# A change to a kernel

A Trainium2 kernel in Tile for eight cores. Each change is traced through the code before it is run; then its result is given, and at the end why.

## The inputs

From the reference program:

~~~python
D_MODEL = 1024
BATCH = 1
SEQ = 512
DEPTH = 1
PLE_DIM = 256
SB_HEADS = 8
SB_HEAD_DIM = 64
SB_BLOCK = 128
RET_HEADS = 8
RET_QK_DIM = 64
RET_V_DIM = 128
RET_CHUNK = 128
ROPE_BASE = 10000.0
D_FF = 2816
CONV_WIDTH = 3
EPS = 1e-6
SB_W = SB_HEADS * SB_HEAD_DIM
RET_QK_W = RET_HEADS * RET_QK_DIM
RET_V_W = RET_HEADS * RET_V_DIM
IN_SPLITS = (SB_W, SB_W, SB_W, RET_QK_W, RET_QK_W, RET_V_W, RET_V_W, D_MODEL, D_MODEL)
D_IN = SB_W * 3 + RET_QK_W * 2 + RET_V_W * 2 + D_MODEL * 2
kernel_name = "hybrid_stickbreak_retention_convglu_ple"
_drawn_inputs = setup_float32
def setup_float32(seed: int = 0) -> dict:
    key = jax.random.key(0)
    ks = jax.random.split(key, 20)
    def nrm(k, shape, fan_in):
        return jax.random.normal(k, shape, jnp.float32) * (fan_in ** -0.5)
    def gain(k, shape):
        return 1.0 + 0.1 * jax.random.normal(k, shape, jnp.float32)
    L = DEPTH
    return {
        "x": jax.random.normal(ks[0], (BATCH, SEQ, D_MODEL), jnp.float32),
        "p": jax.random.normal(ks[1], (DEPTH, BATCH, SEQ, PLE_DIM), jnp.float32),
        "g_mix": gain(ks[2], (L, D_MODEL)),
        "w_in": nrm(ks[3], (L, D_MODEL, D_IN), D_MODEL),
        "sb_q_gain": gain(ks[4], (L, SB_HEADS, SB_HEAD_DIM)),
        "sb_k_gain": gain(ks[5], (L, SB_HEADS, SB_HEAD_DIM)),
        "ret_norm_gain": gain(ks[6], (L, RET_HEADS, RET_V_DIM)),
        "w_branch_sb": nrm(ks[7], (L, SB_W, D_MODEL), SB_W),
        "w_branch_ret": nrm(ks[8], (L, RET_V_W, D_MODEL), RET_V_W),
        "w_out": nrm(ks[9], (L, D_MODEL, D_MODEL), D_MODEL),
        "g_ffn": gain(ks[10], (L, D_MODEL)),
        "w_up": nrm(ks[11], (L, D_MODEL, 2 * D_FF), D_MODEL),
        "conv_w": nrm(ks[12], (L, CONV_WIDTH, D_FF), CONV_WIDTH),
        "conv_b": 0.02 * jax.random.normal(ks[13], (L, D_FF), jnp.float32),
        "w_down": nrm(ks[14], (L, D_FF, D_MODEL), D_FF),
        "g_ple": gain(ks[15], (L, D_MODEL)),
        "w_ple_gate": nrm(ks[16], (L, D_MODEL, D_MODEL), D_MODEL),
        "w_ple_proj": nrm(ks[17], (L, PLE_DIM, D_MODEL), PLE_DIM),
    }
def setup_float32(seed=0):
    import zlib
    import numpy as np
    out = dict(_drawn_inputs(seed))
    spreads = {}
    factors = {'sb_q_gain': 3.773, 'sb_k_gain': 3.613, 'conv_b': 6.035, 'g_ple': 3.797}
    for name, (base, spread) in spreads.items():
        noise = np.random.default_rng([zlib.crc32(name.encode()), seed]).standard_normal(out[name].shape)
        drawn = base * np.exp(spread * noise) if base else spread * noise
        out[name] = __import__('jax').numpy.asarray(drawn.astype(out[name].dtype))
    for name, factor in factors.items():
        out[name] = (out[name] * factor).astype(out[name].dtype)
    return out
def setup_inputs():
    return {k: jnp.asarray(v).astype(jnp.bfloat16) for k, v in setup_float32(0).items()}
~~~

## The kernel

This version passes the check below.

~~~python
import contextlib
import numpy as np
import ml_dtypes
from concourse import mybir
import concourse.bass as bass
from concourse.libnrt import PhysicalAddress, get_dma_mask_from_physical, logical_to_physical_core_id
G = [list(range(8))]
AF = mybir.ActivationFunctionType
OP = mybir.AluOpType
BF = mybir.dt.bfloat16
F32 = mybir.dt.float32
I32 = mybir.dt.int32
EPS = 1e-6
def input_shard_spec():
    return {}
def _rot():
    half = 32
    inv = 10000.0 ** (-np.arange(half) * 2.0 / 64)
    t = np.arange(512)
    ang = (t[None, :].astype(np.float32) * inv[:, None].astype(np.float32)).astype(np.float64)
    cos, sin = np.cos(ang), np.sin(ang)
    tab = np.zeros((8, 128, 2, 512))
    for h in range(8):
        lg = np.log1p(-np.exp2(-5.0 - h))
        gq = np.exp((t - 256.0) * lg)
        gk = np.exp(-(t - 256.0) * lg) * 0.125
        for o, g in ((0, gq), (64, gk)):
            tab[h, o:o + 32, 0] = cos * g
            tab[h, o + 32:o + 64, 0] = cos * g
            tab[h, o:o + 32, 1] = sin * g
            tab[h, o + 32:o + 64, 1] = -sin * g
    return tab.reshape(8 * 128, 1024).astype(ml_dtypes.bfloat16)
def kernel(tc, ins, outs):
    nc = tc.nc
    out = outs[0]
    pid = nc.partition_id()
    r_dram = nc.inline_tensor(_rot(), name="k_rot")
    x = ins["x"][0]
    wi = ins["w_in"][0].rearrange("(k p) c -> p k c", p=128)
    ds = bass.ds
    ENG = mybir.EngineType
    with tc.sbuf_pool(name="sb", bufs=1) as P, tc.sbuf_pool(name="wk", bufs=1) as W, tc.psum_pool(
        name="ps", bufs=1
    ) as PS, tc.manual_schedule(engines={ENG.PE, ENG.Activation, ENG.DVE, ENG.Pool, ENG.SP}):
        def psum(n, bank, shape=(128, 512), dt=F32):
            return PS.tile(list(shape), dt, name=n, tag=f"bank{bank}")
        def after(dma, inst):
            tc.add_manual_dep(
                dma.ins, inst.ins.name,
                mybir.DependencyInfo(mybir.DependencyClass.Sync, mybir.DependencyReason.DATA),
                reason="load order",
            )
        r_gt = P.tile([128, 8, 2, 64], BF, name="r_gt")
        r_yr = P.tile([128, 8, 64], BF, name="r_yr")
        r_ys = P.tile([128, 9, 64], BF, name="r_ys")
        NP = 4
        r_h = [P.tile([128, 8, 2, 64], BF, name=f"r_h{a}") for a in range(NP)]
        r_rs = P.tile([128, 8, 64], F32, name="r_rs")
        r_a = [P.tile([128, 4, 32], BF, name="r_a")]
        r_d = [P.tile([128, 8, 4, 32], BF, name=f"r_d{i}") for i in range(3)]
        r_o = P.tile([128, 2, 8, 256], BF, name="r_o")
        r_tk = [P.tile([128, 8, 2], BF, name=f"r_tk{i}") for i in range(1)]
        sda = [P.tile([128, 8, 4, 32], BF, name=f"sda{i}") for i in range(4)]
        shared = [r_gt, r_yr, r_ys, *r_h, r_rs, *r_tk, *r_a, *r_d, r_o]
        with contextlib.ExitStack() as stack:
            nsem = [0]
            def send(o, s, wait=None, **kw):
                i = nsem[0]
                cc = ccs[0]
                inc = cc.remote_dma_broadcast_einops(o, s, remote_sem=cc.sems[i], **kw)
                if wait is not None:
                    cc.wait_inc(cc.sems[i], inc, acquire=[wait])
                    nsem[0] += 1
                return inc
            gmr = P.tile([8, 128], BF, name="gmr")
            vec = P.tile([18, 128], BF, name="vec")
            cvb = P.tile([4, 352], BF, name="cvb")
            nc.scalar.preload_act_table_set("natural_log_exp_and_others")
            nc.scalar.dma_start(out=gmr[:], in_=ins["g_mix"][0].rearrange("(a b) -> a b", b=128))
            xt = P.tile([128, 4, 1024], BF, name="xt", tag="xt")
            for i in range(4):
                nc.sync.dma_start(out=xt[:, i, :], in_=x[i * 128:(i + 1) * 128, :])
            wqk = P.tile([128, 8, 128], BF, name="wqk")
            nc.sync.dma_start(out=wqk[:, :, 0:64], in_=wi[:, :, ds(pid * 64, 64)])
            nc.sync.dma_start(out=wqk[:, :, 64:128], in_=wi[:, :, ds(pid * 64 + 512, 64)])
            wqr = P.tile([128, 8, 128], BF, name="wqr")
            nc.sync.dma_start(out=wqr[:, :, 0:64], in_=wi[:, :, ds(pid * 64 + 1536, 64)])
            nc.sync.dma_start(out=wqr[:, :, 64:128], in_=wi[:, :, ds(pid * 64 + 2048, 64)])
            wv = P.tile([128, 8, 192], BF, name="wv")
            nc.sync.dma_start(out=wv[:, :, 64:192], in_=wi[:, :, ds(pid * 128 + 2560, 128)])
            nc.sync.dma_start(out=wv[:, :, 0:64], in_=wi[:, :, ds(pid * 64 + 1024, 64)])
            rot = P.tile([128, 2, 512], BF, name="rot")
            nc.sync.dma_start(out=rot[:].rearrange("p a b -> p (a b)"), in_=r_dram[ds(pid * 128, 128), :])
            wg = P.tile([128, 8, 128], BF, name="wg")
            nc.sync.dma_start(out=wg[:], in_=wi[:, :, ds(pid * 128 + 3584, 128)])
            xm = P.tile([64, 1024], BF, name="xm")
            nc.sync.dma_start(out=xm[:], in_=x[ds(pid * 64, 64), :])
            pm = P.tile([64, 256], BF, name="pm")
            nc.sync.dma_start(out=pm[:], in_=ins["p"][0, 0][ds(pid * 64, 64), :])
            wgt = P.tile([128, 8, 256], BF, name="wgt")
            nc.sync.dma_start(out=wgt[:], in_=wi[:, :, ds(pid * 256 + 4608, 256)])
            wbr = P.tile([128, 8, 1024], BF, name="wbr", tag="wbr")
            br = ins["w_branch_ret"][0].rearrange("(k p) c -> p k c", p=128)
            for i in range(4):
                nc.sync.dma_start(out=wbr[:, i * 2:i * 2 + 2, :], in_=br[:, i * 2:i * 2 + 2, :])
            wbs = P.tile([128, 4, 1024], BF, name="wbs", tag="wbs")
            bs = ins["w_branch_sb"][0].rearrange("(k p) c -> p k c", p=128)
            for i in range(2):
                nc.sync.dma_start(out=wbs[:, i * 2:i * 2 + 2, :], in_=bs[:, i * 2:i * 2 + 2, :])
            wo = P.tile([128, 8, 1024], BF, name="wo")
            wo_d = ins["w_out"][0].rearrange("(k p) c -> p k c", p=128)
            def oload(i):
                return nc.sync.dma_start(out=wo[:, :, i * 256:i * 256 + 256], in_=wo_d[:, :, i * 256:i * 256 + 256])
            for i in range(2):
                oload(i)
            zt = P.tile([128, 512], BF, name="zt")
            nc.vector.memset(zt[:], 0.0)
            eps = P.tile([128, 1], F32, name="eps")
            nc.vector.memset(eps[:], EPS)
            mhalf = P.tile([128, 1], F32, name="mhalf")
            nc.vector.memset(mhalf[:], -0.5)
            mhalf = P.tile([128, 1], F32, name="mhalf")
            nc.vector.memset(mhalf[:], -0.5)
            ident = P.tile([128, 128], BF, name="ident")
            def select(t, val, op, fill, sg=1):
                nc.gpsimd.memset(t[:], val)
                nc.gpsimd.affine_select(
                    out=t[:], in_=t[:], compare_op=op, fill=fill, base=0, pattern=[[-sg, 128]], channel_multiplier=sg,
                )
            def const(n):
                return P.tile([128, 128], BF, name=n)
            select(ident, 1.0, OP.is_equal, 0.0)
            nc.gpsimd.dma_start(out=vec[16:17, 0:64], in_=ins["sb_q_gain"][0][ds(pid, 1), :])
            nc.gpsimd.dma_start(out=vec[16:17, 64:128], in_=ins["sb_k_gain"][0][ds(pid, 1), :])
            nc.gpsimd.dma_start(out=vec[17:18, :], in_=ins["ret_norm_gain"][0][ds(pid, 1), :])
            nc.gpsimd.dma_start(out=vec[0:8, :], in_=ins["g_ffn"][0].rearrange("(a b) -> a b", b=128))
            nc.gpsimd.dma_start(out=vec[8:16, :], in_=ins["g_ple"][0].rearrange("(a b) -> a b", b=128))
            c_blk, c_mneg, c_tri, c_nid, c_cm, c_perm = [const("c" + n) for n in ("blk", "mneg", "tri", "nid", "cm", "perm")]
            c_none, c_o128, c_o1024 = [const("c" + n) for n in ("none", "o128", "o1024")]
            nc.vector.memset(c_blk[:], 0.0)
            nc.vector.memset(c_blk[0:64, 0:64], 1.0 / 64)
            nc.vector.memset(c_blk[64:128, 64:128], 1.0 / 64)
            nc.vector.memset(c_none[:], -1.0)
            nc.vector.memset(c_o128[:], 1.0 / 128)
            nc.vector.memset(c_o1024[:], 1.0 / 1024)
            nc.vector.memset(c_perm[:], 0.0)
            select(c_mneg, 0.0, OP.is_gt, -30000.0, -1)
            select(c_tri, -1.0, OP.is_gt, 0.0)
            select(c_nid, -1.0, OP.is_equal, 0.0)
            select(c_cm, 1.0, OP.is_ge, 0.0, -1)
            for r_, c_ in ((32, 0), (0, 32), (96, 64), (64, 96)):
                nc.gpsimd.tensor_copy(c_perm[r_:r_ + 32, c_:c_ + 32], ident[r_:r_ + 32, r_:r_ + 32])
            nc.gpsimd.dma_start(out=cvb[0:3, :], in_=ins["conv_w"][0][:, ds(pid * 352, 352)])
            nc.gpsimd.dma_start(out=cvb[3:4, :], in_=ins["conv_b"][:, ds(pid * 352, 352)])
            abt = []
            for b in range(3):
                ab = W.tile([128, 514], BF, name="ab", bufs=3)
                nc.gpsimd.memset(ab[:, 0:2], 0.0)
                abt.append(ab)
            nc.gpsimd.memset(r_o[:], 0.0)
            cc = stack.enter_context(
                tc.collective(replica_groups=G, shared_outs=[t[:] for t in shared], shared_ins=[sda[0][:]], sems=18)
            )
            ccs = [cc]
            wm = psum("wm", 0)
            for _ in range(5):
                nc.tensor.matmul(wm[:], lhsT=zt[:, 0:128], rhs=zt[:], start=True, stop=True)
            hT = P.tile([128, 8, 512], BF, name="hT", tag="hT")
            vp = psum("vp", 1, (128, 64), BF)
            nc.tensor.transpose(vp[:, 0:8], gmr[:], ident[0:8, 0:8])
            gm = P.tile([128, 8], F32, name="gm")
            nc.vector.tensor_copy(gm[:], vp[:, 0:8])
            ss4 = P.tile([128, 4], F32, name="ss4")
            def sumsq(i):
                junk = W.tile([128, 1024], BF, name="junk", bufs=2)
                nc.scalar.activation(junk[:], xt[:, i, :], AF.Square, accum_out=ss4[:, i:i + 1])
            def tr(i, hf):
                tp = psum("tp", (2 + i * 2 + hf) % 8, (128, 512), BF)
                for k in range(4):
                    kk = hf * 4 + k
                    nc.tensor.transpose(tp[:, k * 128:k * 128 + 128], xt[:, i, kk * 128:kk * 128 + 128], ident[:])
                if i >= 2 and hf == 1:
                    for k in range(4):
                        nc.scalar.mul(hT[:, 4 + k, i * 128:i * 128 + 128], tp[:, k * 128:k * 128 + 128], gm[:, 4 + k:5 + k])
                else:
                    nc.vector.tensor_tensor(
                        out=hT[:, hf * 4:hf * 4 + 4, i * 128:i * 128 + 128],
                        in0=tp[:].rearrange("p (k t) -> p k t", k=4),
                        in1=gm[:, hf * 4:hf * 4 + 4].unsqueeze(2).to_broadcast([128, 4, 128]),
                        op=OP.mult,
                    )
            sumsq(0)
            tr(0, 0)
            tr(0, 1)
            sumsq(1)
            for i in range(1, 4):
                tr(i, 0)
                tr(i, 1)
            sumsq(2)
            junk = W.tile([128, 1024], BF, name="junk", bufs=2)
            nc.vector.tensor_tensor_reduce(
                out=junk[:], in0=xt[:, 3, :], in1=xt[:, 3, :], scale=1.0, scalar=0.0,
                op0=OP.mult, op1=OP.add, accum_out=ss4[:, 3:4],
            )
            def projk(t, w, lo, hi, ks):
                for k in ks:
                    nc.tensor.matmul(t[0:hi - lo, :], lhsT=w[:, k, lo:hi], rhs=hT[:, k, :], start=(k == 0), stop=(k == 7))
            def projh(t, w, hf):
                for k in range(8):
                    nc.tensor.matmul(t[:, hf * 256:hf * 256 + 256], lhsT=w[:, k, :], rhs=hT[:, k, hf * 256:hf * 256 + 256], start=(k == 0), stop=(k == 7))
            p_qk = psum("p_qk", 2)
            projh(p_qk, wqk, 0)
            projh(p_qk, wqk, 1)
            ln4 = P.tile([128, 4], F32, name="ln4")
            r4 = P.tile([128, 4], F32, name="r4")
            nc.scalar.activation(ln4[:], ss4[:], AF.Ln, bias=eps[:], scale=1.0 / 1024)
            nc.scalar.activation(r4[:], ln4[:], AF.Exp, scale=-0.5)
            e4 = P.tile([128, 4], BF, name="e4")
            nc.vector.tensor_scalar(out=e4[:], in0=ss4[:], scalar1=EPS / 1024, scalar2=EPS * EPS, op0=OP.mult, op1=OP.add)
            rhi = P.tile([128, 4], BF, name="rhi")
            nc.vector.tensor_copy(rhi[:], r4[:])
            sq = W.tile([128, 512], BF, name="sq")
            nc.scalar.activation(sq[:], p_qk[:], AF.Square)
            p_qr = psum("p_qr", 4)
            projh(p_qr, wqr, 0)
            rbp = psum("rbp", 3)
            for i in range(4):
                nc.tensor.matmul(rbp[:, i * 128:i * 128 + 128], lhsT=rhi[:, i:i + 1].to_broadcast([128, 128]), rhs=ident[:], start=True, stop=True)
            rb = P.tile([128, 512], F32, name="rb")
            nc.vector.tensor_copy(rb[:], rbp[:])
            msq = psum("msq", 6)
            nc.tensor.matmul(msq[:], lhsT=c_blk[:], rhs=sq[:], start=True, stop=False)
            for i in range(4):
                nc.tensor.matmul(msq[:, i * 128:i * 128 + 128], lhsT=e4[:, i:i + 1].to_broadcast([128, 128]), rhs=ident[:], start=False, stop=(i == 3))
            lnq = W.tile([128, 512], F32, name="lnq", tag="ln")
            nc.scalar.activation(lnq[:], msq[:], AF.Ln)
            rsq = W.tile([128, 512], F32, name="rsq", tag="rs")
            nc.scalar.activation(rsq[:], lnq[:], AF.Exp, scale=-0.5)
            nc.scalar.preload_act_table_set("softplus")
            projh(p_qr, wqr, 1)
            pq = W.tile([128, 512], BF, name="pq")
            t1 = W.tile([128, 512], BF, name="t1")
            t2 = W.tile([128, 512], BF, name="t2")
            nc.vector.tensor_tensor(out=pq[:], in0=p_qr[:], in1=rb[:], op=OP.mult)
            nc.vector.tensor_tensor(out=t1[:], in0=pq[:], in1=rot[:, 0, :], op=OP.mult)
            nc.vector.tensor_tensor(out=t2[:], in0=pq[:], in1=rot[:, 1, :], op=OP.mult)
            vv = P.tile([128, 4, 192], BF, name="vv")
            pvs = [psum("pv", 7), None]
            def vproj(t):
                for k in range(8):
                    nc.tensor.matmul(
                        pvs[t // 2][:, (t % 2) * 192:(t % 2) * 192 + 192], lhsT=hT[:, k, t * 128:t * 128 + 128], rhs=wv[:, k, :],
                        start=(k == 0), stop=(k == 7),
                    )
            def vevac(i2):
                nc.vector.tensor_tensor(
                    out=vv[:, i2 * 2:i2 * 2 + 2, :], in0=pvs[i2][:, 0:384].rearrange("p (a b) -> p a b", a=2),
                    in1=r4[:, i2 * 2:i2 * 2 + 2].unsqueeze(2).to_broadcast([128, 2, 192]), op=OP.mult,
                )
            vproj(0)
            vproj(1)
            vp2 = psum("vp2", 5, (128, 64), BF)
            nc.tensor.transpose(vp2[:, 0:18], vec[:], ident[0:18, 0:18])
            vt = P.tile([128, 18], F32, name="vt")
            nc.vector.tensor_copy(vt[:], vp2[:, 0:18])
            g_ffn, g_ple = vt[:, 0:8], vt[:, 8:16]
            qkg = P.tile([128, 2], F32, name="qkg")
            nc.vector.tensor_scalar(out=qkg[0:64, 0:1], in0=vt[0:64, 16:17], scalar1=0.125, scalar2=None, op0=OP.mult)
            nc.vector.tensor_copy(qkg[64:128, 0:1], vt[64:128, 16:17])
            pr = psum("pr", 3)
            nc.tensor.matmul(pr[:], lhsT=ident[:], rhs=t1[:], start=True, stop=False)
            nc.tensor.matmul(pr[:], lhsT=c_perm[:], rhs=t2[:], start=False, stop=True)
            pvs[1] = psum("pv", 4)
            vproj(2)
            vproj(3)
            rq = P.tile([64, 512], BF, name="rq")
            rk = P.tile([64, 512], BF, name="rk")
            nc.vector.tensor_copy(rk[:], pr[64:128, :])
            nc.scalar.copy(rq[:], pr[0:64, :])
            vevac(0)
            qn = P.tile([64, 512], BF, name="qn")
            kn = P.tile([64, 512], BF, name="kn")
            for h in (slice(256, 512), slice(0, 256)):
                nc.vector.scalar_tensor_tensor(out=kn[:, h], in0=p_qk[64:128, h], scalar=qkg[64:128, 0:1], in1=rsq[64:128, h], op0=OP.mult, op1=OP.mult)
                nc.vector.scalar_tensor_tensor(out=qn[:, h], in0=p_qk[0:64, h], scalar=qkg[0:64, 0:1], in1=rsq[0:64, h], op0=OP.mult, op1=OP.mult)
            S = P.tile([128, 4, 512], BF, name="S")
            sps = []
            for j in range(4):
                n = 512 - 128 * j
                sp_ = psum("s", (5, 6, 7, 3)[j])
                sps.append(sp_)
                nc.tensor.matmul(sp_[:, 0:n], lhsT=rk[:, j * 128:j * 128 + 128], rhs=rq[:, 128 * j:], start=True, stop=True)
                if n > 128:
                    nc.scalar.copy(S[:, j, 128 * j + 128:], sp_[:, 128:n])
            vevac(1)
            for j in range(4):
                nc.vector.tensor_tensor(out=S[:, j, 128 * j:128 * j + 128], in0=sps[j][:, 0:128], in1=c_cm[:], op=OP.mult)
            segs = [(0, 0, 512), (1, 0, 384), (2, 0, 256), (3, 256, 384)]
            z23, z1, z0 = psum("z23", 0), psum("z1", 1), psum("z0", 2)
            zb = [z0, z1, z23, z23]
            def zmm(j):
                _, a, b = segs[j]
                nc.tensor.matmul(zb[j][:, a:b], lhsT=kn[:, j * 128:j * 128 + 128], rhs=qn[:, 128 * j:], start=True, stop=False)
                nc.tensor.matmul(zb[j][:, a:a + 128], lhsT=ident[:], rhs=c_mneg[:], start=False, stop=True)
            for j in (3, 2, 1, 0):
                zmm(j)
            yr = psum("yr", 4)
            for j in range(4):
                nc.tensor.matmul(yr[:, 128 * j:], lhsT=vv[:, j, 64:192], rhs=S[:, j, 128 * j:], start=(j == 0), stop=(j == 3))
            spt = [P.tile([128, 512], BF, name="sp0"), P.tile([128, 384], BF, name="sp1"), P.tile([128, 384], BF, name="sp2")]
            snt = [P.tile([128, 512], BF, name="sn0"), P.tile([128, 384], BF, name="sn1"), P.tile([128, 384], BF, name="sn2")]
            sof = lambda tl, j, a, b: (tl[2][:, 256 + a:256 + b] if j == 3 else tl[j][:, a:b])
            for j in (2, 1, 0):
                n = (512, 384, 384)[j]
                nc.scalar.activation(spt[j][:], zb[j][:, 0:n], AF.Softplus)
                nc.scalar.activation(snt[j][:], zb[j][:, 0:n], AF.Softplus, scale=-1.0)
            nc.scalar.preload_act_table_set("natural_log_exp_and_others")
            sqr = W.tile([128, 512], BF, name="sqr", tag="sq")
            yrb = W.tile([128, 512], BF, name="yrb")
            nc.vector.tensor_copy(yrb[:], yr[:])
            nc.vector.tensor_tensor(out=sqr[:], in0=yrb[:], in1=yrb[:], op=OP.mult)
            p_g = psum("p_g", 5)
            projk(p_g, wg, 0, 128, range(5))
            msr = psum("msr", 6)
            nc.tensor.matmul(msr[:], lhsT=c_o128[:], rhs=sqr[:], start=True, stop=True)
            projk(p_g, wg, 0, 128, range(5, 8))
            lnr = W.tile([128, 512], F32, name="lnr", tag="ln")
            nc.scalar.activation(lnr[:], msr[:], AF.Ln, bias=eps[:])
            rsr = W.tile([128, 512], F32, name="rsr", tag="rs")
            nc.scalar.activation(rsr[:], lnr[:], AF.Exp, scale=-0.5)
            rg5 = P.tile([128, 1], F32, name="rg5")
            nc.vector.tensor_scalar(out=rg5[:], in0=vt[:, 17:18], scalar1=0.5, scalar2=None, op0=OP.mult)
            g05 = P.tile([128, 8], F32, name="g05")
            nc.vector.tensor_scalar(out=g05[:], in0=g_ffn, scalar1=0.5, scalar2=None, op0=OP.mult)
            gr = W.tile([128, 512], BF, name="gr")
            nc.vector.tensor_tensor(out=gr[:], in0=p_g[:], in1=rb[:], op=OP.mult)
            A = P.tile([128, 4, 512], BF, name="A")
            wps = {}
            def wmm(j):
                n = 512 - 128 * j
                w_ = wps[j] = psum("w", (6, 0, 2, 1)[j])
                nc.tensor.matmul(w_[:, 0:n], lhsT=c_nid[:], rhs=sof(snt, j, 0, n), start=True, stop=False)
                nc.tensor.matmul(w_[:, 0:n], lhsT=c_tri[:], rhs=sof(spt, j, 0, n), start=False, stop=(j == 3))
                for j2 in range(j + 1, 4):
                    o = 128 * (j2 - j)
                    nc.tensor.matmul(w_[:, o:n], lhsT=c_none[:], rhs=sof(spt, j2, 0, n - o), start=False, stop=(j2 == 3))
            def aexp(j):
                nc.scalar.activation(A[:, j, 128 * j:], wps[j][:, 0:512 - 128 * j], AF.Exp)
            for j in (3, 2, 1, 0):
                wmm(j)
            nc.scalar.preload_act_table_set("exp_and_others")
            thg = W.tile([128, 512], BF, name="thg", tag="pq")
            nc.scalar.activation(thg[:], gr[:], AF.Tanh, scale=0.5)
            for j in (3, 2, 1, 0):
                aexp(j)
            yn = W.tile([128, 512], BF, name="yn", tag="t2")
            gsl = W.tile([128, 512], BF, name="gsl", tag="t1")
            nc.vector.scalar_tensor_tensor(out=yn[:], in0=yr[:], scalar=rg5[:], in1=rsr[:], op0=OP.mult, op1=OP.mult)
            nc.vector.scalar_tensor_tensor(out=gsl[:], in0=thg[:], scalar=1.0, in1=gr[:], op0=OP.add, op1=OP.mult)
            s_yr = P.tile([128, 8, 64], BF, name="s_yr")
            l_yr = nc.vector.tensor_tensor(out=s_yr[:].rearrange("p a b -> p (a b)"), in0=yn[:], in1=gsl[:], op=OP.mult)
            after(oload(2), l_yr)
            send(r_yr[:], s_yr[:], r_yr[:], rearrange="R p S f -> S p R f")
            s_gt = P.tile([128, 2, 8, 64], BF, name="s_gt")
            for b in range(2):
                pg = psum("pgt", (7, 3)[b])
                projk(pg, wgt, b * 128, b * 128 + 128, range(8))
                gts = W.tile([128, 512], BF, name="gts", bufs=2)
                nc.vector.tensor_tensor(out=gts[:], in0=pg[:], in1=rb[:], op=OP.mult)
                last_g = nc.scalar.activation(s_gt[:, b, :, :].rearrange("p a b -> p (a b)"), gts[:], AF.Tanh, scale=0.5)
                n_gt = send(r_gt[:, :, b, :], s_gt[:, b], rearrange="R p S f -> S p R f")
            cc.wait_inc(cc.sems[nsem[0]], 2 * n_gt, acquire=[r_gt[:]])
            nsem[0] += 1
            ysb = psum("ysb", 1)
            for j in range(4):
                nc.tensor.matmul(ysb[0:64, 128 * j:], lhsT=vv[:, j, 0:64], rhs=A[:, j, 128 * j:], start=(j == 0), stop=(j == 3))
            s_ys = P.tile([64, 8, 64], BF, name="s_ys")
            nc.vector.tensor_copy(s_ys[:].rearrange("p a b -> p (a b)"), ysb[0:64, :])
            n1 = send(r_ys[0:64, 1:9, :], s_ys[:], rearrange="R p S f -> S p R f")
            n2 = send(r_ys[64:128, 0:8, :], s_ys[:], rearrange="R p S f -> S p R f")
            cc.wait_inc(cc.sems[nsem[0]], n1 + n2, acquire=[r_ys[:]])
            nsem[0] += 1
            pxm = psum("pxm", 7, (128, 8, 64), BF)
            for k in range(8):
                nc.tensor.transpose(pxm[:, k, :], xm[:, k * 128:k * 128 + 128], ident[0:64, 0:64])
            after(oload(3), last_g)
            xTm = P.tile([128, 8, 64], F32, name="xTm")
            xTg = P.tile([128, 8, 64], F32, name="xTg")
            nc.vector.tensor_copy(xTm[:], pxm[:])
            nc.gpsimd.tensor_tensor(out=xTg[:], in0=xTm[:], in1=g_ffn.unsqueeze(2).to_broadcast([128, 8, 64]), op=OP.mult)
            wup_d = ins["w_up"][0].rearrange("(k p) c -> p k c", p=128)
            wa = P.tile([128, 8, 352], BF, name="wa")
            wu = P.tile([128, 8, 352], BF, name="wu")
            def wload(w_, off, i):
                return nc.sync.dma_start(out=w_[:, i * 4:i * 4 + 4, :], in_=wup_d[:, i * 4:i * 4 + 4, ds(pid * 352 + off, 352)])
            wload(wa, 0, 0)
            wload(wa, 0, 1)
            gtv = r_gt[:].rearrange("p r b f -> p (r b) f")
            mr = W.tile([128, 8, 64], BF, name="mr", tag="ln")
            msb = W.tile([128, 8, 64], BF, name="msb", tag="rs")
            mg = W.tile([128, 8, 64], BF, name="mg")
            def branch(t, w_, src, n_k, c0, gw):
                for c in range(gw):
                    cc_ = c0 + c
                    for k in range(n_k):
                        nc.tensor.matmul(t[:, c, :], lhsT=w_[:, k, cc_ * 128:cc_ * 128 + 128], rhs=src(k), start=(k == 0), stop=(k == n_k - 1))
            for g_ in range(2):
                pb = psum("pbr", (2, 3)[g_], (128, 4, 64))
                branch(pb, wbr, lambda k: r_yr[:, k, :], 8, g_ * 4, 4)
                h = slice(g_ * 4, g_ * 4 + 4)
                nc.vector.scalar_tensor_tensor(out=mr[:, h], in0=gtv[:, 8 + g_ * 4:12 + g_ * 4, :], scalar=1.0, in1=pb[:], op0=OP.add, op1=OP.mult)
            pbs = []
            for i in range(4):
                pbs.append(psum("pbs", (7, 5, 6, 3)[i], (128, 2, 64)))
                branch(pbs[i], wbs, lambda k: r_ys[:, 2 * k + 1, :], 4, i * 2, 2)
            def m1(i):
                h = slice(i * 2, i * 2 + 2)
                nc.vector.scalar_tensor_tensor(out=msb[:, h], in0=gtv[:, h], scalar=1.0, in1=pbs[i][:], op0=OP.add, op1=OP.mult)
            def m2(a, b):
                h = slice(a * 2, b * 2)
                nc.vector.tensor_tensor(out=mg[:, h], in0=msb[:, h], in1=mr[:, h], op=OP.add)
            m1(0)
            m1(1)
            m2(0, 2)
            m1(2)
            m1(3)
            m2(2, 4)
            s_h = P.tile([128, 8, 64], BF, name="s_h")
            x2T = P.tile([128, 8, 64], F32, name="x2T")
            sq2 = W.tile([128, 8, 64], BF, name="sq2")
            nc.scalar.preload_act_table_set("natural_log_exp_and_others")
            pos = [psum("po", bk, (128, 64))[:] for bk in (4, 0, 1, 2)]
            pos += [None] * 4
            def wout(c, ks):
                for k in ks:
                    nc.tensor.matmul(pos[c], lhsT=wo[:, k, c * 128:c * 128 + 128], rhs=mg[:, k, :], start=(k == 0), stop=(k == 7))
            for c in range(4):
                wout(c, range(4))
            for q in range(4):
                h = slice(q * 2, q * 2 + 2)
                if q >= 2:
                    po = psum("po", (7, 6)[q - 2], (128, 2, 64))
                    pos[2 * q], pos[2 * q + 1] = po[:, 0, :], po[:, 1, :]
                for c in (2 * q, 2 * q + 1):
                    wout(c, range(4, 8) if c < 4 else range(8))
                for c in (2 * q, 2 * q + 1):
                    l_sh = nc.vector.scalar_tensor_tensor(out=s_h[:, c, :], in0=pos[c], scalar=g05[:, c:c + 1], in1=xTg[:, c, :], op0=OP.mult, op1=OP.add)
                send(r_h[q][:], s_h[:, h, :], r_h[q][:], repeat="R p c f -> S p R c f")
                if q == 3:
                    after(wload(wu, 2816, 0), l_sh)
                for c in (2 * q, 2 * q + 1):
                    nc.vector.scalar_tensor_tensor(out=x2T[:, c, :], in0=pos[c], scalar=0.5, in1=xTm[:, c, :], op0=OP.mult, op1=OP.add)
                nc.scalar.activation(sq2[:, h], x2T[:, h], AF.Square)
            psm = psum("psm", 5, (128, 256), BF)
            for i, (lo, hi) in enumerate(((0, 128), (128, 256), (256, 352))):
                nc.tensor.transpose(psm[0:hi - lo, i * 4:i * 4 + 4], cvb[:, lo:hi], ident[0:4, 0:4])
            for k in range(2):
                nc.tensor.transpose(psm[:, 64 + k * 64:128 + k * 64], pm[:, k * 128:k * 128 + 128], ident[0:64, 0:64])
            cvt = P.tile([128, 12], F32, name="cvt")
            nc.vector.tensor_copy(cvt[:, 0:8], psm[:, 0:8])
            nc.vector.tensor_copy(cvt[0:96, 8:12], psm[0:96, 8:12])
            pT = P.tile([128, 2, 64], BF, name="pT")
            nc.vector.tensor_copy(pT[:].rearrange("p a b -> p (a b)"), psm[:, 64:192])
            blks = [(0, 128), (128, 256), (256, 352)]
            pu = {}
            def bank(nm):
                if nm not in pu:
                    n = 256 if nm == "y" else 512
                    pu[nm] = psum(f"up_{nm}", {"a0": 3, "a1": 7, "x": 5, "u0": 4, "u1": 0, "y": 1}[nm], (128, n // 64, 64))
                return pu[nm]
            def up(nm, ps_):
                t, w, (lo, hi) = bank(nm), wa if nm[0] == "a" else wu, blks[int(nm[1])]
                for k in ks_of(ps_):
                    nc.tensor.matmul(t[:], lhsT=w[:, k, lo:hi], rhs=r_h[k // 2][:, :, k % 2, :], start=(k == 0), stop=(k == 7))
            def ks_of(ps_):
                return [2 * q + i for q in ps_ for i in range(2)]
            def up_x(ps_):
                t = bank("x")
                for k in ks_of(ps_):
                    for i in range(4):
                        w = wa[:, k, 256 + i * 32:288 + i * 32] if i < 3 else wu[:, k, 320:352]
                        nc.tensor.matmul(t[i * 32:i * 32 + 32], lhsT=w, rhs=r_h[k // 2][:, :, k % 2, :], start=(k == 0), stop=(k == 7))
            def up_y():
                t = bank("y")
                for k in range(8):
                    for i in range(2):
                        nc.tensor.matmul(t[i * 64:i * 64 + 64], lhsT=wu[:, k, 256:320], rhs=r_h[k // 2][:, i * 4:i * 4 + 4, k % 2, :], start=(k == 0), stop=(k == 7))
            up("a0", [0])
            up("a1", [0])
            pm2 = psum("pm2", 6)
            for k in range(8):
                nc.tensor.matmul(pm2[:, 0:64], lhsT=c_o1024[:], rhs=sq2[:, k, :], start=(k == 0), stop=(k == 7))
            ln2 = W.tile([128, 64], F32, name="ln2")
            nc.scalar.activation(ln2[:], pm2[:, 0:64], AF.Ln, bias=eps[:])
            s_rs = P.tile([128, 64], F32, name="s_rs")
            l_rs = nc.scalar.activation(s_rs[:], ln2[:], AF.Exp, scale=-0.5)
            send(r_rs[:], s_rs[:], r_rs[:], repeat="R p f -> S p R f")
            after(wload(wu, 2816, 1), l_rs)
            nc.scalar.preload_act_table_set("gelu_apprx_tanh_and_others")
            up("a0", [1, 2, 3])
            up("a1", [1, 2, 3])
            rsv = r_rs[:].rearrange("p a b -> p (a b)")
            wd = P.tile([128, 3, 1024], BF, name="wd")
            wpp = P.tile([128, 2, 1024], BF, name="wpp", tag="xt")
            wpg = P.tile([128, 8, 1024], BF, name="wpg", tag="wbr")
            act = [P.tile([128, 512], BF, name=f"act{b}") for b in range(3)]
            c0s = [W.tile([128, 512], F32, name="c0", bufs=3) for _ in range(3)]
            def rows(b):
                return blks[b][1] - blks[b][0]
            def wcol(b, j):
                return cvt[0:rows(b), b * 4 + j:b * 4 + j + 1]
            def flat(t):
                return t.rearrange("p a b -> p (a b)")
            def conv(b):
                n, src = rows(b), pu[("a0", "a1", "x")[b]]
                first = nc.vector.tensor_tensor(out=abt[b][0:n, 2:], in0=flat(src[0:n]), in1=rsv[0:n], op=OP.mult)
                nc.scalar.mul(c0s[b][0:n], abt[b][0:n, 2:514], wcol(b, 2))
                return first
            def tap(eng, b, j):
                n = rows(b)
                eng.scalar_tensor_tensor(out=c0s[b][0:n], in0=abt[b][0:n, j:j + 512], scalar=wcol(b, j), in1=c0s[b][0:n], op0=OP.mult, op1=OP.add)
            def gelu(b):
                n = rows(b)
                nc.scalar.activation(c0s[b][0:n], c0s[b][0:n], AF.Gelu_apprx_tanh, bias=wcol(b, 3))
            def gate(out_, ge, u):
                nc.vector.tensor_tensor(out=out_, in0=ge, in1=flat(u), op=OP.mult)
            l_ab = conv(0)
            after(nc.sync.dma_start(
                out=wd[:, 0:2, :],
                in_=ins["w_down"][0][ds(pid * 352, 256), :].rearrange("(k p) c -> p k c", p=128),
            ), l_ab)
            nc.sync.dma_start(out=wd[0:96, 2, :], in_=ins["w_down"][0][ds(pid * 352 + 256, 96), :])
            nc.sync.dma_start(out=wpp[:], in_=ins["w_ple_proj"][0].rearrange("(k p) c -> p k c", p=128))
            wpg_d = ins["w_ple_gate"][0].rearrange("(k p) c -> p k c", p=128)
            for i in range(4):
                nc.sync.dma_start(out=wpg[:, i * 2:i * 2 + 2, :], in_=wpg_d[:, i * 2:i * 2 + 2, :])
            up_x(range(4))
            conv(1)
            tap(nc.vector, 0, 1)
            tap(nc.vector, 0, 0)
            gelu(0)
            up("u0", range(4))
            conv(2)
            tap(nc.vector, 1, 1)
            tap(nc.vector, 1, 0)
            gelu(1)
            up("u1", range(4))
            tap(nc.vector, 2, 1)
            tap(nc.vector, 2, 0)
            gelu(2)
            gate(act[0][:], c0s[0][:], pu["u0"][:])
            up_y()
            gate(act[1][:], c0s[1][:], pu["u1"][:])
            gate(act[2][64:96], c0s[2][64:96], pu["x"][96:128])
            for i in range(2):
                gate(act[2][0:64, i * 256:i * 256 + 256], c0s[2][0:64, i * 256:i * 256 + 256], pu["y"][i * 64:i * 64 + 64])
            pps = P.tile([128, 2, 256], BF, name="pps")
            gp32 = P.tile([128, 8], F32, name="gp32")
            nc.vector.tensor_scalar(out=gp32[:], in0=g_ple, scalar1=1.0 / 32, scalar2=None, op0=OP.mult)
            x3T = P.tile([128, 2, 8, 32], F32, name="x3T")
            x3g = P.tile([128, 2, 8, 32], BF, name="x3g")
            x3h = P.tile([128, 2, 8, 32], BF, name="x3h")
            sq3 = P.tile([128, 2, 8, 32], BF, name="sq3")
            s_tk = [P.tile([128, 2], BF, name=f"s_tk{i}") for i in range(1)]
            th = P.tile([128, 2, 256], BF, name="th")
            xp = P.tile([128, 2, 256], F32, name="xp")
            qd = P.tile([128, 2, 256], BF, name="qd")
            s_o = P.tile([128, 2, 256], BF, name="s_o")
            pds = {}
            def down(hf, c, ks):
                if (hf, c) not in pds:
                    pds[hf, c] = psum("pd", (3, 7, 6, 2, 4, 5, 1, 0)[c], (128, 256))
                for b in ks:
                    n = blks[b][1] - blks[b][0]
                    nc.tensor.matmul(
                        pds[hf, c][:], lhsT=wd[0:n, b, c * 128:c * 128 + 128],
                        rhs=act[b][0:n].rearrange("p (s f) -> p s f", s=8)[:, :, hf * 32:hf * 32 + 32],
                        start=(b == 0), stop=(b == 2),
                    )
            def evac(hf, c):
                nc.vector.tensor_tensor(
                    out=sda[hf * 2 + c // 4][:, :, c % 4, :], in0=pds[hf, c][:].rearrange("p (s f) -> p s f", s=8),
                    in1=r_rs[:, :, hf * 32:hf * 32 + 32], op=OP.mult,
                )
            def exchange(i):
                send(r_d[i][:], sda[1 + i][:], r_d[i][:], rearrange="R p S c f -> S p R c f")
            def reduce(i):
                nc.gpsimd.tensor_copy(s_tk[i][:], sda[i][:, 7, 3, 30:32])
                inc = cc.remote_dma_broadcast_einops(r_tk[i][:], s_tk[i][:], remote_sem=cc.sems[nsem[0]], repeat="R p f -> S p R f")
                cc.wait_inc(cc.sems[nsem[0]], inc, acquire=[r_tk[i][:]], block_collective=True)
                nsem[0] += 1
                inc = cc.remote_dma_broadcast_einops(r_a[i][:], sda[i][:], remote_sem=cc.sems[nsem[0]], reduce="R p S c f -> S p c f", op=OP.add)
                cc.wait_inc(cc.sems[nsem[0]], inc, acquire=[r_a[i][:]], acquire_for_writing=[sda[i][:]])
                nsem[0] += 1
            def qt(t, cq):
                return t[cq * 32:cq * 32 + 32]
            def residual(hf, c0, src, eng, between=lambda: None):
                s = (slice(None), hf, slice(c0, c0 + 4))
                eng.tensor_tensor(out=x3T[s], in0=src, in1=x2T[:, c0:c0 + 4, hf * 32:hf * 32 + 32], op=OP.add)
                between()
                scaled(hf, c0, eng)
            def scaled(hf, c0, eng):
                s = (slice(None), hf, slice(c0, c0 + 4))
                eng.tensor_tensor(out=x3g[s], in0=x3T[s], in1=gp32[:, c0:c0 + 4].unsqueeze(2).to_broadcast([128, 4, 32]), op=OP.mult)
                nc.scalar.activation(sq3[s], x3T[s], AF.Square)
            def gather(i, bank):
                ps_ = psum("psum_q", bank, (128, 128))
                for r in range(8):
                    nc.tensor.matmul(ps_[:], lhsT=ident[:], rhs=r_d[i][:, r, :, :].rearrange("p c f -> p (c f)"), start=(r == 0), stop=(r == 7))
                return ps_[:].rearrange("p (c f) -> p c f", f=32)
            def low(hf, c0, c1):
                s = (slice(None), hf, slice(c0, c1))
                nc.scalar.copy(x3h[s], x3T[s])
            pg = [None, None]
            pms, pt = [None, None], [None, None]
            def msum(hf):
                pms[hf] = psum("pms", (1, 0)[hf], (128, 1))
                for cq in range(4):
                    for k in range(8):
                        nc.tensor.matmul(qt(pms[hf], cq), lhsT=sq3[:, hf, k, :], rhs=c_o1024[:, 0:1], start=(k == 0), stop=(k == 7))
            def ple(hf, ks):
                if pg[hf] is None:
                    pg[hf] = psum("pg", (4, 5)[hf], (128, 256))
                for k in ks:
                    for cq in range(4):
                        nc.tensor.matmul(qt(pg[hf], cq), lhsT=x3g[:, hf, k, :], rhs=wpg[:, k, cq * 256:cq * 256 + 256], start=(k == 0), stop=(k == 7))
            def tok(hf):
                pt[hf] = psum("pt", (7, 3)[hf], (128, 256))
                for o in range(2):
                    for cq in range(4):
                        oo = qt(pt[hf], cq)[:, o * 128:o * 128 + 128]
                        nc.tensor.matmul(oo, lhsT=x3h[:, hf, cq * 2 + o, :], rhs=ident[:], start=True, stop=True)
            rn = [None, None]
            def rnorm(hf):
                ms = W.tile([128, 1], F32, name="ms", bufs=2)
                nc.vector.tensor_scalar(out=ms[:], in0=pms[hf][:], scalar1=EPS, scalar2=1.0 / 256, op0=OP.add, op1=OP.mult)
                rn[hf] = W.tile([128, 1], F32, name="rn", bufs=2)
                nc.gpsimd.tensor_tensor(out=rn[hf][:], in0=ms[:], in1=mhalf[:], op=OP.pow)
            def tanh(hf):
                nc.scalar.activation(th[:, hf], pg[hf][:], AF.Tanh, scale=rn[hf][:, 0:1])
            def xpart(hf):
                nc.vector.tensor_tensor(out=xp[:, hf], in0=pps[:, hf], in1=pt[hf][:], op=OP.add)
            def gated(hf):
                nc.vector.tensor_tensor(out=qd[:, hf], in0=th[:, hf], in1=pps[:, hf], op=OP.mult)
            def final(hf):
                nc.vector.tensor_tensor(out=s_o[:, hf], in0=qd[:, hf], in1=xp[:, hf], op=OP.add)
            for b in (0, 1):
                for c in range(4):
                    down(0, c, [b])
            for c in range(8):
                down(0, c, [2] if c < 4 else [0, 1, 2])
                evac(0, c)
                if c == 3:
                    reduce(0)
            exchange(0)
            for c in range(8):
                down(1, c, [0, 1, 2])
                evac(1, c)
                if c == 3:
                    exchange(1)
                    residual(0, 0, r_a[0][:], nc.gpsimd)
                    low(0, 0, 4)
            exchange(2)
            ppp = psum("ppp", 3)
            for hf in range(2):
                for k in range(2):
                    for cq in range(4):
                        nc.tensor.matmul(
                            qt(ppp, cq)[:, hf * 256:hf * 256 + 256], lhsT=pT[:, k, hf * 32:hf * 32 + 32],
                            rhs=wpp[:, k, cq * 256:cq * 256 + 256], start=(k == 0), stop=(k == 1),
                        )
            red = W.tile([128, 2, 32], F32, name="red")
            nc.vector.tensor_reduce(out=red[:], in_=r_d[0][:, :, 0:2, :].rearrange("p r c f -> p c f r"), op=OP.add, axis=mybir.AxisListType.X)
            pq0 = psum("psum_q", 7, (128, 64))
            for r in range(8):
                nc.tensor.matmul(pq0[:], lhsT=ident[:], rhs=r_d[0][:, r, 2:4, :].rearrange("p c f -> p (c f)"), start=(r == 0), stop=(r == 7))
            nc.vector.tensor_tensor(out=x3T[:, 0, 6:8, :], in0=pq0[:].rearrange("p (c f) -> p c f", f=32), in1=x2T[:, 6:8, 0:32], op=OP.add)
            nc.vector.tensor_tensor(out=x3T[:, 0, 4:6, :], in0=red[:], in1=x2T[:, 4:6, 0:32], op=OP.add)
            scaled(0, 4, nc.vector)
            low(0, 4, 8)
            nc.scalar.mul(pps[:].rearrange("p a b -> p (a b)"), ppp[:], 0.5)
            ple(0, range(4))
            msum(0)
            rnorm(0)
            pq0 = gather(1, 6)
            residual(1, 0, pq0, nc.vector)
            low(1, 0, 4)
            ple(0, range(4, 8))
            tanh(0)
            tok(0)
            xpart(0)
            pq1 = gather(2, 2)
            gated(0)
            residual(1, 4, pq1, nc.vector)
            final(0)
            so_sem = [cc.sems[nsem[0] + i] for i in range(4)]
            def collect(pieces):
                for arm in tc.SwitchCoreId([ENG.Pool]):
                    rank = arm.logical % 8
                    phys = [logical_to_physical_core_id(arm.logical - rank + r, arm.node_id_4, trn_type="TRN2") for r in range(8)]
                    to = PhysicalAddress.from_phys(phys[0], node_id=arm.node_id_4)
                    masks = [get_dma_mask_from_physical(p_, phys[0]) for p_ in phys]
                    for i, hf, a, b in pieces:
                        cc.remote_dma(
                            r_o[a:b, hf, rank], s_o[a:b, hf], remote_sem=so_sem[i],
                            pid=to.pnc, routing_id=to.rid, dma_engine_mask=masks[rank],
                        )
                    if rank == 0:
                        for i, hf, a, b in pieces:
                            cc.wait_inc(so_sem[i], sum(bin(m).count("1") for m in masks), acquire=[r_o[a:b, hf]])
            collect([(0, 0, 0, 64), (1, 0, 64, 128)])
            low(1, 4, 8)
            ple(1, range(4))
            ple(1, range(4, 6))
            msum(1)
            rnorm(1)
            ple(1, range(6, 8))
            tok(1)
            xpart(1)
            tanh(1)
            gated(1)
            final(1)
            collect([(2, 1, 0, 64), (3, 1, 64, 128)])
            ov = out[0].rearrange("(r h t) (q f) -> h q t r f", r=8, h=2, q=4)
            for arm in tc.SwitchCoreId([ENG.SP, ENG.Activation]):
                if arm.logical % 8 == 0:
                    for hf in range(2):
                        for cq in range(4):
                            (nc.sync, nc.scalar)[cq % 2].dma_start(out=ov[hf, cq], in_=r_o[cq * 32:cq * 32 + 32, hf])
~~~

## The check

Each version is built for the chip and then run in the instruction-level simulator with its race detector on. The run must end, and the outputs must be finite and agree with the reference within bounds. A version can fail by a data race, a semaphore race, a deadlock, NaN or inf, wrong values, a read of memory that it has not written, or a refusal by the build. The simulator fills memory that was never written with NaN and refuses most reads of bytes that still belong to an earlier tile. Tile gives a tile its slot at its first write; tiles of one tag take their slots in the order in which the code first writes them, while other ready work may be reordered; a deadlock over slots is found when the kernel is built.

## Change 1, to the kernel above

~~~diff
--- before.py
+++ after.py
@@ -555,8 +555,8 @@
             for i in range(2):
                 gate(act[2][0:64, i * 256:i * 256 + 256], c0s[2][0:64, i * 256:i * 256 + 256], pu["y"][i * 64:i * 64 + 64])
             pps = P.tile([128, 2, 256], BF, name="pps")
-            gp32 = P.tile([128, 8], F32, name="gp32")
-            nc.vector.tensor_scalar(out=gp32[:], in0=g_ple, scalar1=1.0 / 32, scalar2=None, op0=OP.mult)
+            gph = P.tile([128, 8], F32, name="gph")
+            nc.vector.tensor_scalar(out=gph[:], in0=g_ple, scalar1=0.5, scalar2=None, op0=OP.mult)
             x3T = P.tile([128, 2, 8, 32], F32, name="x3T")
             x3g = P.tile([128, 2, 8, 32], BF, name="x3g")
             x3h = P.tile([128, 2, 8, 32], BF, name="x3h")
@@ -601,7 +601,7 @@
                 scaled(hf, c0, eng)
             def scaled(hf, c0, eng):
                 s = (slice(None), hf, slice(c0, c0 + 4))
-                eng.tensor_tensor(out=x3g[s], in0=x3T[s], in1=gp32[:, c0:c0 + 4].unsqueeze(2).to_broadcast([128, 4, 32]), op=OP.mult)
+                eng.tensor_tensor(out=x3g[s], in0=x3T[s], in1=gph[:, c0:c0 + 4].unsqueeze(2).to_broadcast([128, 4, 32]), op=OP.mult)
                 nc.scalar.activation(sq3[s], x3T[s], AF.Square)
             def gather(i, bank):
                 ps_ = psum("psum_q", bank, (128, 128))
@@ -632,10 +632,8 @@
                         nc.tensor.matmul(oo, lhsT=x3h[:, hf, cq * 2 + o, :], rhs=ident[:], start=True, stop=True)
             rn = [None, None]
             def rnorm(hf):
-                ms = W.tile([128, 1], F32, name="ms", bufs=2)
-                nc.vector.tensor_scalar(out=ms[:], in0=pms[hf][:], scalar1=EPS, scalar2=1.0 / 256, op0=OP.add, op1=OP.mult)
                 rn[hf] = W.tile([128, 1], F32, name="rn", bufs=2)
-                nc.gpsimd.tensor_tensor(out=rn[hf][:], in0=ms[:], in1=mhalf[:], op=OP.pow)
+                nc.gpsimd.tensor_scalar(out=rn[hf][:], in0=pms[hf][:], scalar1=EPS, scalar2=-0.5, op0=OP.add, op1=OP.pow)
             def tanh(hf):
                 nc.scalar.activation(th[:, hf], pg[hf][:], AF.Tanh, scale=rn[hf][:, 0:1])
             def xpart(hf):
@@ -680,18 +678,17 @@
             low(0, 4, 8)
             nc.scalar.mul(pps[:].rearrange("p a b -> p (a b)"), ppp[:], 0.5)
             ple(0, range(4))
-            msum(0)
-            rnorm(0)
             pq0 = gather(1, 6)
             residual(1, 0, pq0, nc.vector)
             low(1, 0, 4)
             ple(0, range(4, 8))
+            msum(0)
+            rnorm(0)
             tanh(0)
             tok(0)
             xpart(0)
             pq1 = gather(2, 2)
-            gated(0)
-            residual(1, 4, pq1, nc.vector)
+            residual(1, 4, pq1, nc.vector, lambda: gated(0))
             final(0)
             so_sem = [cc.sems[nsem[0] + i] for i in range(4)]
             def collect(pieces):
@@ -711,10 +708,9 @@
             collect([(0, 0, 0, 64), (1, 0, 64, 128)])
             low(1, 4, 8)
             ple(1, range(4))
-            ple(1, range(4, 6))
             msum(1)
             rnorm(1)
-            ple(1, range(6, 8))
+            ple(1, range(4, 8))
             tok(1)
             xpart(1)
             tanh(1)
~~~

### Trace

1. The hunks, in order.
 - Hunk 1: `gp32` ([128, 8] F32, pool P, scale 1/32) becomes `gph` with the same shape and scale 0.5.
 - Hunk 2: `scaled` reads `gph[:, c0:c0 + 4]` in place of `gp32`.
 - Hunk 3: `rnorm` drops the tile `ms` and its Vector instruction. The Pool instruction becomes `nc.gpsimd.tensor_scalar(out=rn[hf][:], in0=pms[hf][:], scalar1=EPS, scalar2=-0.5, op0=OP.add, op1=OP.pow)`. Its input is `pms[hf]`, which `msum` allocates with `psum("pms", (1, 0)[hf], (128, 1))`.
 - Hunk 4: `msum(0)` and `rnorm(0)` move behind `gather(1, 6)`, `residual(1, 0, ...)`, `low(1, 0, 4)` and `ple(0, range(4, 8))`. `gated(0)` moves into `residual` as `between`.
 - Hunk 5: `ple(1, range(4, 6))` and `ple(1, range(6, 8))` merge into `ple(1, range(4, 8))` after `rnorm(1)`.

2. Hunk 1 and hunk 2, the name. Does any remaining line read `gp32`? Its only reader printed is `scaled`, which the diff changes. `gph` is written by the Vector instruction from `g_ple`, that is `vt[:, 8:16]`, before any call of `scaled`. The shape [128, 8] sliced to 4 columns, unsqueezed and broadcast to [128, 4, 32] is as before. No unwritten bytes are read here.

3. Hunk 1 with hunk 3, the arithmetic. Before: `ms = (m + EPS) / 256` with m the mean square, and `rn = ms ** -0.5 = 16 * (m + EPS) ** -0.5`. The gain was g/32, so the argument of tanh was g * x * 16 / 32 * rsqrt, which is 0.5 * g * x * rsqrt. After: g * 0.5 and `(m + EPS) ** -0.5`, whose product is the same 0.5 * g * x * rsqrt. The factor 32 between the two gains is a power of two, so the bf16 rounding in `x3g` is unchanged in relative terms. As numbers the change agrees with the old form.

4. Hunk 3, the operand's memory. `pms[hf]` comes from the helper `psum`, which returns `PS.tile(list(shape), dt, name=n, tag=f"bank{bank}")`, and `PS` is `tc.psum_pool(...)`. It is the output of `nc.tensor.matmul(qt(pms[hf], cq), ...)`, so it lies in PSUM, bank 1 for hf = 0 and bank 0 for hf = 1. In the old form the Vector engine read `pms[hf][:]` and wrote `ms` in the SBUF pool W. Pool then read `ms[:]` and `mhalf[:]`, both in SBUF. In the new form Pool reads `pms[hf][:]` itself.

5. Is such a read legal for Pool? The Trainium skill's page on PSUM states that GpSimd has no PSUM port in either direction and that any GpSimd instruction with a PSUM operand fails the back end's verifier, with the message "GPSIMD Instructions cannot access PSUM". Could some layer move the instruction to another engine? The line names `nc.gpsimd` explicitly; it is not `nc.any`, and Pool is among the engines under `manual_schedule`. Nothing between `msum` and `rnorm` copies `pms` to SBUF: the instruction that did so was the deleted `tensor_scalar` into `ms`. The operand therefore stays in PSUM on the Pool engine.

6. Do the other Pool instructions in the file hold to that rule? `xTg` is computed from `xTm` and `g_ffn`, both SBUF. `residual(0, 0, r_a[0][:], nc.gpsimd)` reads `r_a`, `x2T` and `x3T`, all from P, and `scaled` on Pool reads `x3T` and `gph`, SBUF as well. `s_tk` is copied from `sda`, also SBUF. Step 5's instruction is the only one printed with a PSUM operand on Pool, and it is traced twice, by `rnorm(0)` and `rnorm(1)`.

7. Other points of the instruction. `rn` is [128, 1] F32 and `in0` is [128, 1] F32, with two immediates. Values are positive after adding EPS, so the power gives no NaN. The removal of `ms` leaves `mhalf` written and unread by `rnorm`; that leaves a dead constant only.

8. Hunk 4, `msum(0)` moved. Its matmuls read all of `sq3[:, 0, k, :]` for k = 0..7. Columns 0..3 come from `residual(0, 0, ...)`, which calls `scaled(0, 0, eng)`; columns 4..7 come from `scaled(0, 4, nc.vector)`. Both precede the new place. `tanh(0)` reads `rn[0]` and `pg[0]`, and still follows `rnorm(0)` and the last `ple(0, ...)`.

9. Hunk 4, banks. `pms` for hf = 0 takes bank 1, whose earlier user is `pds[1, 6]`, evacuated inside the second `down` loop. `gather(1, 6)` uses bank 6, earlier `pds[1, 2]`, also evacuated. `pg[0]` is in bank 4 (earlier `pds[1, 4]`), and `pt[0]` in bank 7 follows `psum_q` there, whose reader is the `x3T[:, 0, 6:8, :]` line. The write order within bank 1 does not change, since `up_y`, `pds` and `pms` keep their sequence. No slot cycle appears.

10. Hunk 4, `between`. The signature is `def residual(hf, c0, src, eng, between=lambda: None)`, so the fifth positional argument is legal. `residual(1, 4, pq1, nc.vector, lambda: gated(0))` writes `x3T`, then traces `gated(0)`, which reads `th[:, 0]` and `pps[:, 0]` and writes `qd[:, 0]`, then calls `scaled(1, 4, nc.vector)`. `tanh(0)` was traced earlier and writes `th[:, 0]`; `final(0)` follows and reads `qd[:, 0]` and `xp[:, 0]`. Producers come before consumers.

11. Hunk 5. `ple(1, range(4))` starts the group with k = 0 and `ple(1, range(4, 8))` ends it with k = 7; `msum(1)` in between writes bank 0, while `pg[1]` is in bank 5. The accumulation in bank 5 is not touched by `msum(1)`'s start flags, because the PSUM page of the Trainium skill confines the clear to the bank written. `rnorm(1)` repeats the operand of step 4 in bank 0.

12. Weighing. The reorderings and the scale factors close. The one fault is the Pool read of `pms[hf][:]` in PSUM, which depends on no schedule and is met while the instruction is built or verified, before any simulated value exists. Forecast: the build refuses the kernel at the `nc.gpsimd.tensor_scalar` line in `rnorm`.

Verdict before the run: the build refuses it (chance of passing: 3 in 100).

### Result

The version was refused by the build.

~~~text
AssertionError: tensor_scalar on nc.gpsimd: op0=add and op1=pow must each be one of bypass, add, subtract, mult, max, min, is_equal, is_gt, is_ge, is_le, is_lt, the Pool engine's TENSOR_SCALAR op set (neuron-cc: NCC_IXCG966 "Instruction engine check failed (Pool)"; a bit-vector op pair is a Vector-engine-only form there, NCC_IBIR766). not_equal and the bit-vector ops run on nc.vector.tensor_scalar; divide, pow, mod and abs_max on neither engine's tensor_scalar
~~~

## Trying a fix

The message refuses the `nc.gpsimd.tensor_scalar` of `rnorm` because op0=add and op1=pow must both lie in Pool's TENSOR_SCALAR set, and `pow` does not; it adds that neither engine's `tensor_scalar` has it. The new line in `rnorm` brings this in; the old one used `tensor_tensor` with `mhalf`. Its PSUM operand, found in steps 4 and 5, is a second fault that the message does not name: `pms[hf]` sits in banks 1 and 0. A repair that keeps the power on Pool must supply an accepted power form and an SBUF input. Vector therefore adds EPS while copying `pms[hf]` into `ms`, and Pool raises `ms` to `mhalf`. The factor 1/256 stays out, since `gph` holds 0.5. Moving only the instruction to Vector would keep the refused `pow`. No other printed `tensor_scalar` uses it.

~~~diff
--- before.py
+++ after.py
@@ -634,5 +634,7 @@
             def rnorm(hf):
                 rn[hf] = W.tile([128, 1], F32, name="rn", bufs=2)
-                nc.gpsimd.tensor_scalar(out=rn[hf][:], in0=pms[hf][:], scalar1=EPS, scalar2=-0.5, op0=OP.add, op1=OP.pow)
+                ms = W.tile([128, 1], F32, name="ms", bufs=2)
+                nc.vector.tensor_scalar(out=ms[:], in0=pms[hf][:], scalar1=EPS, scalar2=None, op0=OP.add)
+                nc.gpsimd.tensor_tensor(out=rn[hf][:], in0=ms[:], in1=mhalf[:], op=OP.pow)
             def tanh(hf):
                 nc.scalar.activation(th[:, hf], pg[hf][:], AF.Tanh, scale=rn[hf][:, 0:1])
~~~

Pool again runs the `tensor_tensor` power that the passing kernel ran, with `ms` and `mhalf` in SBUF, so both faults close. With `gph` at 0.5 and no 1/256, the tanh argument is unchanged. `ms` takes the two small slots it had before. The remaining risk is the moved `msum(0)`, `rnorm(0)` and `gated(0)`, with `msum(1)` and `rnorm(1)` of hunk 5, not yet run; their producers all come earlier in each engine's order, so a cycle looks unlikely. Chance of passing: 93 in 100.

The patched version passed the check.

The run confirms that the build takes the new `ms` and power lines and that the outputs agree; the patched version was not run on a chip. The patch cures the fault for the check. It gives up the removal of `ms` and of its Vector instruction, and keeps the 0.5 gain, the dropped 1/256 and the reordering. The moves of `msum(0)`, `rnorm(0)` and `gated(0)` passed only together with the rest. The printed code shows no other place to mend.

## Why change 1 failed

The rule comes from the assertion itself: a Pool `tensor_scalar` takes each of its two ops from a fixed set. `add` is in it, so `op1=OP.pow` alone trips the assertion, and `rnorm(0)` is the first call traced. Before the change the power was a Pool `tensor_tensor` with `mhalf`, outside that rule, and Vector's write of `ms` kept PSUM away from Pool. Which check would fire on the PSUM operand with a legal op was not run.

On a chip. The build refuses this version, so no program exists and nothing reaches a chip.

The trace in hindsight. The outcome and the line were right, but the named cause was not the reported one. Steps 4 and 5 decided on the PSUM operand, a real second violation by the PSUM page; the patched version lacks it, since Vector now reads `pms`. The assertion is about `op1=OP.pow`, which no step tested.

Step 12 is false in "The one fault is the Pool read of `pms[hf][:]` in PSUM": the line has two. Step 7 looked at the immediates and the value range but passed over the op pair. Step 3 has a wrong number in "The factor 32 between the two gains": 0.5 against 1/32 is a factor of 16, also a power of two, so its conclusion on the rounding stands.

The first result settles that the build stops at this instruction. It does not confirm the PSUM refusal. The pass of the patched version supports the conclusions of step 3 and steps 8 to 11 only in the simulator.

To carry over. For every Pool `tensor_scalar`, fused or not, check each op against that instruction's own op set: `pow` is accepted in Pool `tensor_tensor` and refused there, and by the message Vector's `tensor_scalar` has no `pow` either. For any Pool instruction, check also that no operand is in PSUM.
